# A change to a kernel

A Trainium2 kernel in raw Bass. Each change is traced through the code before it is run; then its result is given, and at the end why.

## The inputs

From the reference program:

~~~python
D_MODEL = 1024
BATCH = 1
SEQ = 1024
DEPTH = 1
DEC_BATCH = 1
DEC_SEQ = 64
PAST_LEN = 1024
CHUNK = 64
QUERY_BLOCK = 128
MIX_WIDTH = D_MODEL
RET_HEADS = 4
RET_HEAD_DIM = MIX_WIDTH // 2 // RET_HEADS
RET_WIDTH = RET_HEADS * RET_HEAD_DIM
RET_ROPE_THETA = 10000.0
ATT_HEADS = 8
ATT_HEAD_DIM = (MIX_WIDTH - RET_WIDTH) // ATT_HEADS
ATT_WIDTH = ATT_HEADS * ATT_HEAD_DIM
ATT_KV_HEADS = 2
ATT_ROT_DIM = ATT_HEAD_DIM // 4
ATT_ROPE_THETA = 500000.0
IDX_HEADS = 8
IDX_DIM = 64
IDX_ROT_DIM = IDX_DIM // 4
MAX_TOPK = 256
NORM_EPS = 1e-6
SPLIT_SIZES = (RET_WIDTH, RET_WIDTH, RET_WIDTH, RET_WIDTH,
               ATT_WIDTH, ATT_KV_HEADS * ATT_HEAD_DIM, ATT_KV_HEADS * ATT_HEAD_DIM, ATT_WIDTH,
               IDX_HEADS * IDX_DIM, IDX_DIM, IDX_HEADS)
D_IN = sum(SPLIT_SIZES)
SPLIT_POINTS = tuple(sum(SPLIT_SIZES[:i + 1]) for i in range(len(SPLIT_SIZES) - 1))
kernel_name = "hybrid_retention_dsa_stream_step"
_drawn_inputs = setup_inputs
def setup_inputs(seed: int = 0) -> dict:
    key = jax.random.key(seed)
    ks = jax.random.split(key, 11)
    f32 = jnp.float32
    return {
        'x_prompt': jax.random.normal(ks[0], (BATCH, SEQ, D_MODEL), f32),
        'x_sample': jax.random.normal(ks[1], (DEC_BATCH, DEC_SEQ, D_MODEL), f32),
        'state_ret': 0.05 * jax.random.normal(ks[2], (DEPTH, DEC_BATCH, RET_HEADS, RET_HEAD_DIM, RET_HEAD_DIM), f32),
        'cache_k': jax.random.normal(ks[3], (DEPTH, DEC_BATCH, PAST_LEN, ATT_KV_HEADS, ATT_HEAD_DIM), f32),
        'cache_v': jax.random.normal(ks[4], (DEPTH, DEC_BATCH, PAST_LEN, ATT_KV_HEADS, ATT_HEAD_DIM), f32),
        'cache_kidx': jax.random.normal(ks[5], (DEPTH, DEC_BATCH, PAST_LEN, IDX_DIM), f32),
        'norm_g': 1.0 + 0.05 * jax.random.normal(ks[6], (DEPTH, D_MODEL), f32),
        'w_in': jax.random.normal(ks[7], (DEPTH, D_MODEL, D_IN), f32) * (D_MODEL ** -0.5),
        'ret_gn_g': 1.0 + 0.05 * jax.random.normal(ks[8], (DEPTH, RET_WIDTH), f32),
        'w_out': jax.random.normal(ks[9], (DEPTH, MIX_WIDTH, D_MODEL), f32) * (MIX_WIDTH ** -0.5),
        'final_g': 1.0 + 0.05 * jax.random.normal(ks[10], (D_MODEL,), f32),
    }
def setup_inputs(seed=0):
    import zlib
    import numpy as np
    out = dict(_drawn_inputs(seed))
    spreads = {}
    factors = {'ret_gn_g': 3.006, 'cache_k': 2.672}
    for name, (base, spread) in spreads.items():
        noise = np.random.default_rng([zlib.crc32(name.encode()), seed]).standard_normal(out[name].shape)
        drawn = base * np.exp(spread * noise) if base else spread * noise
        out[name] = __import__('jax').numpy.asarray(drawn.astype(out[name].dtype))
    for name, factor in factors.items():
        out[name] = (out[name] * factor).astype(out[name].dtype)
    return out
~~~

## The kernel

This version passes the check below. Parts that the changes do not touch are left out, as marked.

~~~python
from contextlib import ExitStack
from math import erf, sqrt
import numpy as np
import concourse.bass as bass
from concourse import mybir
F32 = mybir.dt.float32
F32R = mybir.dt.float32r
BF16 = mybir.dt.bfloat16
ALU = mybir.AluOpType
ACT = mybir.ActivationFunctionType
AX_X = mybir.AxisListType.X
P = 128
D = 1024
KD = D // P
SEQ, DEC, PAST = 1024, 64, 1024
CHUNK = 64
NT = SEQ // P
TILES = NT + 1
SAMPLE = NT
RH, RD = 4, 128
AH, HD, KVH = 8, 64, 2
IH = 8
# ... lines 23 to 26 left out
BW = 512
# ... lines 28 to 56 left out
    order, last, exps = scores(0) + scores(1) + [("exp", 0, 0)], None, 1
# ... lines 58 to 99 left out
PRODUCTS = 3 * KD
# ... lines 101 to 103 left out
    before = done = AHEAD.get(t, 0)
# ... lines 105 to 129 left out
def constants():
# ... lines 131 to 145 left out
    first = (m < DEC) & (n < 2 * DEC)
# ... lines 147 to 171 left out
def hybrid_stream_step(nc, x_prompt, x_sample, state_ret, cache_k, cache_v, cache_kidx, norm_g, w_in,
# ... lines 173 to 184 left out
    k_out, v_out = (a.rearrange("t h d -> t (h d)") for a in (k_out, v_out))
    ks_out, vs_out, is_out = (a[0, 0] for a in (k_s, v_s, kidx_s))
# ... lines 187 to 193 stand in the diff
            size = int(np.prod(shape[1:])) * (2 if dt == BF16 else 4)
            where = place if at is None else at
            t = nc.alloc_sbuf_tensor_at(name, shape, dt, offset=where[0])
            where[0] += (size + 31) // 32 * 32
            return t
        SLOTS = 4
        where_slots, w_bytes = place[0], KD * BW * 4
        w_hi = [sb(f"w_hi{s}", [P, KD, BW], F32R) for s in range(SLOTS)]
        w_lo = [sb(f"w_lo{s}", [P, KD, BW], F32R) for s in range(SLOTS)]
        EARLY = 4
        at = [where_slots + (SLOTS - 1) * w_bytes]
        early = [sb(f"early{g}", [P, EARLY, BW], at=at) for g in range(2)]
        at = [where_slots + (2 * SLOTS - 1) * w_bytes]
# ... lines 207 to 214 left out
        rope_t = sb("rope_t", [P, TILES, 2 * ROT])
# ... lines 216 to 218 left out
        group_sq = sb("group_sq", [P, 4])
        rstd = sb("rstd", [P, 4])
# ... lines 221 to 229 stand in the diff
        kiT_hi, kiT_lo = (sb(f"kiT_{x}", [P, NK], F32R) for x in ("hi", "lo"))
        v_sb = sb("v_sb", [P, TILES, KVH * HD])
# ... lines 232 to 255 left out
        at = [phase_start]
        rq_row, rk_row, rv_row = (sb(f"{x}_row", [P, RH, RD], at=at) for x in ("rq", "rk", "rv"))
        rtmp = sb("rtmp", [P, RH, RD], at=at)
# ... lines 259 to 261 left out
        state = sb("state", [P, RH, RD], at=at)
        dec_t, start_t, dec_s = (sb(n, [P, RH, P], at=at) for n in ("dec_t", "start_t", "dec_s"))
        ro = sb("ro", [P, RH, RD], at=at)
        gn_t = sb("gn_t", [P, BW], at=at)
        rot_r = sb("rot_r", [P, 4, RD // 2], at=at)
        gate = sb("gate", [P, D], at=at)
# ... lines 268 to 275 stand in the diff
        bank = [ctx.enter_context(nc.psum_tensor(f"bank{b}", [P, BW], F32)) for b in range(NB)]
        filled = [ctx.enter_context(nc.semaphore(f"filled{b}")) for b in range(NB)]
        drained = [ctx.enter_context(nc.semaphore(f"drained{b}")) for b in range(NB)]
        def sem(name):
            return ctx.enter_context(nc.semaphore(name))
# ... lines 281 to 293 left out
        xn_ready = sem("xn_ready")
        xT_stored = sem("xT_stored")
# ... lines 296 to 301 stand in the diff
        q_roped = sem("q_roped")
        kv_roped = sem("kv_roped")
# ... lines 304 to 325 left out
        ro_stored = sem("ro_stored")
# ... lines 327 to 336 left out
        use = {}
        turn = [0]
        def take(key, b=None):
# ... lines 340 to 396 left out
        def of(key):
            return bank[bank_use(key)[0]]
        def wait_filled(eng, key):
            b, n = bank_use(key)
            eng.wait_ge(filled[b], n + 1)
        def wait_drained(eng, key):
            b, n = bank_use(key)
            eng.wait_ge(drained[b], n + 1)
        def wait_free(eng, key):
            b, n = bank_use(key)
            if not (isinstance(n, int) and n == 0):
                eng.wait_ge(drained[b], n)
        def fills(key):
            return filled[bank_use(key)[0]], 1
# ... lines 411 to 426 left out
        def hi_no(s, phase, t):
            if isinstance(t, int) and (s, phase, t) in hi_at:
                return hi_at[s, phase, t]
            return hi_o + int(s[-1]) + 2 * t + 1
# ... lines 431 to 454 left out
        def half_rows(a):
            return slice(a * HD, (a + 1) * HD)
# ... lines 457 to 468 left out
            return 1 + t if what == "y" else t
        def power_no(what, t):
# ... lines 471 to 476 stand in the diff
        def slot_items(slot, what):
            return [(slot, what, k) for k in range(KD)]
        items = (slot_items(0, "iq") + slot_items(1, "kv") + slot_items(2, "aq") + slot_items(3, "rq")
                 + [(None, "ci", b) for b in range(2)]
                 + slot_items(0, "rk") + slot_items(2, "rv") + slot_items(1, "rg")
                 + slot_items(3, "ag") + slot_items(0, "wo0") + slot_items(2, "wo1"))
        COLS = {"iq": [(C_IQ, 0, BW)], "kv": [(C_IK, 0, HD), (C_AK, HD, 2 * KVH * HD), (C_IW, HD + 2 * KVH * HD, IH)],
# ... lines 484 to 490 left out
        def staged_at(i):
            slot, w, _ = items[i]
# ... lines 493 to 500 left out
        for slot, w, k in items:
# ... lines 502 to 506 left out
        SLOT = {w: slot for slot, w, _ in items}
        WIDTH = {w: sum(c[2] for c in COLS[w]) for w in COLS}
# ... lines 509 to 516 left out
        def _(sp):
            def load(i):
                slot, w, k = items[i]
# ... lines 520 to 530 left out
                else:
                    rows = wo_rows if w.startswith("wo") else w_rows
                    for src, dst, n in COLS[w]:
                        sp.dma_start(buf[:, dst:dst + n], rows[:, k, src:src + n]).then_inc(done, 16)
            def load_early(w):
                for k in range(0, KD, EARLY):
# ... lines 537 to 543 left out
                    if i >= 4 * EARLY:
                        _, w2, k2 = items[i - 3 * EARLY - 1]
                        sp.wait_ge(w_split, split_no[w2, k2])
# ... lines 547 to 549 left out
            def load_x(t):
                wait_filled(sp, ("x1", "A", t - 1))
                for half in range(2):
                    src = xs if t == SAMPLE else xp[t * P + half * DEC:t * P + (half + 1) * DEC, :]
                    sp.dma_start(xin[half * DEC:(half + 1) * DEC, :], src).then_inc(x_in, 16)
            def load_cached_keys(g):
                wait_filled(sp, ("turn_ck", 0, 1) if g else ("x1", "A", SAMPLE))
                for to in range(2):
                    sp.dma_start(xin[:].rearrange("p (b a d) -> p b a d", a=2, d=HD)[:, :, to, :],
# ... lines 559 to 565 stand in the diff
                    if isinstance(t, int) and (phase, t) == ("R", 0):
                        if half == 0:
                            wait_filled(sp, ("aq", "A", SAMPLE))
                            sp.wait_ge(xT_stored, 16 * TILES)
                    elif half == 0:
                        sp.wait_ge(xT_half_used, spill_no(phase, t))
                    elif isinstance(t, int) and (phase, t) == ("O", 1):
# ... lines 573 to 584 stand in the diff
                    sp.wait_ge(y_stored, 32 * t)
                for half in range(2):
                    src = xp[bass.ds(t * P + half * DEC, DEC), :]
                    sp.dma_start(y_row[half * DEC:(half + 1) * DEC, :], src).then_inc(y_in, 16)
            def load_y_sample():
                sp.wait_ge(mixed_ready, 2 * TILES)
                for half in range(2):
                    sp.dma_start(gate[half * DEC:(half + 1) * DEC, :], xs).then_inc(y_last_in, 16)
# ... lines 593 to 636 left out
        def _(pe):
            def turn_x(t):
                pe.wait_ge(xn_ready, t + 1)
                for half in range(2):
                    key = (f"x{half}", "A", t)
                    wait_free(pe, key)
                    for j in range(4):
                        k = 4 * half + j
                        mm = pe.transpose(of(key)[:, j * P:(j + 1) * P], xin[:, k * P:(k + 1) * P], ident[:])
                    mm.then_inc(*fills(key))
            def product(key, slot, width, hi, lo, w=None, part=(0, PRODUCTS), x=None, last=False):
                if part[0] == 0:
                    wait_free(pe, key)
                out = of(key)[:, 0:width]
                for i in range(*part):
                    k, which = i // 3, i % 3
                    if x and which == 0 and k % 4 == 0:
                        if x[0] == "first":
                            pe.wait_ge(xT_0_in, 16)
                        elif x[0] == "spill":
                            pe.wait_ge(xT_in[k // 4], 16 * (x[1] + 1))
                        else:
                            wait_drained(pe, (f"{x[0]}{k // 4}", *x[1:]))
                    if w and which == 0:
                        pe.wait_ge(w_split, split_no[w, k])
                    mm = pe.matmul(out, (lo if which == 2 else hi)[:, k, :],
                                   (w_lo if which == 1 else w_hi)[slot][:, k, 0:width],
                                   start=(i == 0), stop=(i == PRODUCTS - 1))
                    if last and i == PRODUCTS // 2 - 1:
# ... lines 666 to 673 stand in the diff
                for j in range(n):
                    mm = pe.transpose(of(key)[:, j * P:(j + 1) * P], rows[:, j * P:(j + 1) * P], ident[:])
                mm.then_inc(*fills(key))
            def turn_heads(key, row, heads):
                wait_free(pe, key)
                for j, h in enumerate(heads):
                    mm = pe.transpose(of(key)[:, j * P:(j + 1) * P], row[:, h].rearrange("p a d -> p (a d)"), ident[:])
                mm.then_inc(*fills(key))
# ... lines 682 to 739 left out
            def attend(t):
# ... lines 741 to 743 left out
                for kind, h, n in attention_order(t):
# ... lines 745 to 765 left out
                    else:
# ... lines 767 to 771 left out
                        for j, (blk, rows) in enumerate(groups_of(t)[n]):
                            last = blk == len([1 for g in groups_of(t) for _ in g]) - 1
                            mm = pe.matmul(of(("attended", t))[:, h * HD:(h + 1) * HD],
# ... lines 775 to 798 left out
            def retain(t, st, ahead, first=False):
# ... lines 800 to 808 left out
                for h in range(RH):
                    mm = pe.matmul(of(key)[:, h * P:(h + 1) * P], rkT[:, h, :], rqT[:, h, :], start=True, stop=True)
# ... lines 811 to 815 left out
                for h in range(RH):
                    mm = pe.matmul(of(key)[:, h * RD:(h + 1) * RD], kd_row[:, h, :], rv_row[:, h, :],
                                   start=True, stop=True)
                mm.then_inc(*fills(key))
# ... lines 820 to 825 left out
                else:
                    wait_drained(pe, ("kv", "R", t - 1))
                wait_drained(pe, ("scores", "R", t))
                key = ("out", "R", t)
                wait_free(pe, key)
                for h in range(RH):
                    out = of(key)[:, h * RD:(h + 1) * RD]
                    pe.matmul(out, rqdT[:, h, :], st[:, h, :], start=True, stop=False)
                    mm = pe.matmul(out, rsT[:, h, :], rv_row[:, h, :], start=False, stop=True)
# ... lines 835 to 840 stand in the diff
                retain(t, state, (lambda: project_r("q", t + 1), lambda: project_r("k", t + 1),
                                  lambda: project_r("v", t + 1)), first)
# ... lines 843 to 857 stand in the diff
            retain(SAMPLE, state_s, (lambda: gate_r(0, True), lambda: None, lambda: gate_a(0, True)))
            def turn_mixed(t):
                for half in range(2):
                    pe.wait_ge(mixed_ready, 2 * t + half + 1)
                    turn_rows((f"turn{half}", "O", t), mixed[:, half * BW:(half + 1) * BW], 4)
            def out_tile(t, first=False, gates=True, t_last=False):
                if gates:
                    gate_r(t + 1)
# ... lines 866 to 871 stand in the diff
                        turn_mixed(SAMPLE)
            out_tile(0, first=True)
            with pe.Fori(1, NT - 1) as t:
                out_tile(t)
            out_tile(NT - 1, t_last=True)
            out_tile(SAMPLE, gates=False)
        @block.scalar
        def _(act):
# ... lines 880 to 889 left out
            def hi(key, dst, src=None):
                wait_filled(act, key)
                act.copy(dst, of(key)[:] if src is None else src).then_inc(hi_ready, 1)
# ... lines 893 to 895 left out
            def square_x(t):
                act.wait_ge(x_in, 32 * (t + 1))
                act.activation(probs[1][:, 0:D], xin[:], ACT.Square, accum_out=x_sq[:, 0:1]).then_inc(x_squared, 1)
# ... lines 899 to 904 left out
            def hi_cached_keys(g):
                for half in range(2):
                    key = ("turn_ck", g, half)
                    wait_filled(act, key)
                    ins = act.copy(kT_hi[:, g, half * BW:(half + 1) * BW], of(key)[:])
                ins.then_inc(hi_ready, 1)
            def hi_x(t):
# ... lines 912 to 918 stand in the diff
                elif name == "aq":
                    key = ("aq", "A", t)
# ... lines 921 to 923 left out
                    act.copy(aq_row[:].rearrange("p h d -> p (h d)"), of(key)[:]).then_inc(*drains(key))
                elif name == "iq":
# ... lines 926 to 929 left out
                    act.copy(q_row[:].rearrange("p h d -> p (h d)"), of(key)[:]).then_inc(*drains(key))
                elif name == "kv":
# ... lines 932 to 937 left out
                    act.copy(iw_row[:], of(key)[:, 5 * HD:KVW]).then_inc(rowed, 1)
# ... lines 939 to 957 left out
            def attend(t):
                for kind, h, g in copy_order(t):
# ... lines 960 to 967 left out
                    elif kind == "turn":
# ... lines 969 to 974 left out
                        if full:
                            ins = act.copy(pT[n % 2][:, 0:len(full), :],
# ... lines 977 to 1008 left out
            for t in range(TILES):
# ... lines 1010 to 1022 left out
                if searched(t):
                    n = keys_of(t)
                    if t == SAMPLE:
                        for c, (a, b) in enumerate(chunks_of(t)):
                            wait_filled(act, ("fold", c))
                            act.copy(idx[:, a:b], of(("fold", c))[:, 0:b - a]).then_inc(*drains(("fold", c)))
# ... lines 1029 to 1042 left out
                if t + 2 < TILES:
                    square_x(t + 2)
                if 2 <= t <= 5:
# ... lines 1046 to 1051 stand in the diff
                if not (isinstance(t, int) and t == 0):
                    wait_filled(act, ("out", "R", t - 1))
                act.copy(rv_row[:].rearrange("p h d -> p (h d)"), of(key)[:]).then_inc(*drains(key))
            def turned(t):
                key = ("turn_q", "R", t)
                wait_filled(act, key)
                act.copy(rqT[:].rearrange("p h d -> p (h d)"), of(key)[:]).then_inc(*drains(key))
                key = ("turn_k", "R", t)
                wait_filled(act, key)
                act.copy(rkT[:].rearrange("p h d -> p (h d)"), of(key)[:]).then_inc(*drains(key))
            def square(t):
                key = ("out", "R", t)
                wait_filled(act, key)
                if not (isinstance(t, int) and t == 0):
                    act.wait_ge(ro_stored, 16 * t)
                for h in range(RH):
                    ins = act.activation(ro[:, h, :], of(key)[:, h * RD:(h + 1) * RD], ACT.Square,
                                         accum_out=group_sq[:, h:h + 1])
                ins.then_inc(squared, 1)
# ... lines 1071 to 1078 left out
            for k in range(6, KD):
                round_w("rg", k)
            with act.Fori(1, NT - 1) as t:
                turned(t)
# ... lines 1083 to 1091 stand in the diff
            turned(SAMPLE)
            for k in range(6, KD):
                round_w("ag", k)
            for k in range(4):
                round_w("wo0", k)
            def gates(t):
                for half, name in enumerate(("rg", "ag")):
                    key = (name, "O", t)
                    wait_filled(act, key)
                    if not (isinstance(t, int) and t == 0):
                        act.wait_ge(mixed_ready, 2 * t - 1 + half)
                    act.activation(gate[:, half * BW:(half + 1) * BW], of(key)[:], ACT.Silu)\
# ... lines 1104 to 1110 stand in the diff
                round_w("wo0", k)
            hi_mixed(0)
# ... lines 1113 to 1123 stand in the diff
                i = item_no[w, k]
                dve.wait_ge(w_rounded, split_no[w, k])
                g = ones8 if w.startswith("wo") else g_in
                dve.scalar_tensor_tensor(
                    out=w_lo[SLOT[w]][:, k, 0:WIDTH[w]], in0=raw(i)[:, 0:WIDTH[w]],
# ... lines 1129 to 1133 left out
            def mean_square(no):
# ... lines 1135 to 1138 left out
                dve.scalar_tensor_tensor(out=mean2[:], in0=parts[:, :, 2], scalar=4.0 / D, in1=mean2[:],
                                         op0=ALU.mult, op1=ALU.add).then_inc(stat_done, 1)
                dve.wait_ge(stat_done, STAT * no + 3)
                dve.tensor_reduce(mean_sq[:, 0:1], mean2[:], AX_X, ALU.add).then_inc(stat_done, 1)
# ... lines 1143 to 1153 left out
            def lo(key, hi_index, dst, hi, src=None):
                dve.wait_ge(hi_ready, hi_index)
                dve.tensor_tensor(dst, of(key)[:] if src is None else src, hi.bitcast(F32), ALU.subtract)\
                   .then_inc(*drains(key))
            def lo_queries(name, t, dst):
                key = (name, "A", t)
                for a in range(2):
                    dve.wait_ge(hi_ready, hi_no(f"{name}{a}", "A", t))
                    ins = dve.tensor_tensor(packed(t, dst, a, half_rows(1 - a)), turned_heads(t, key, a),
                                            packed(t, dst, a, half_rows(a)).bitcast(F32), ALU.subtract)
                ins.then_inc(*drains(key))
# ... lines 1165 to 1167 left out
            def lo_cached_keys(g):
                dve.wait_ge(hi_ready, hi_no(f"ck{g}", "A", SAMPLE))
                for half in range(2):
                    c = slice(half * BW, (half + 1) * BW)
                    key = ("turn_ck", g, half)
                    dve.tensor_tensor(kT_lo[:, g, c], of(key)[:], kT_hi[:, g, c].bitcast(F32), ALU.subtract)\
                       .then_inc(*drains(key))
# ... lines 1175 to 1182 stand in the diff
                ins.then_inc(topk_step, 1)
                dve.wait_ge(topk_step, steps[0])
            def add_index(t):
                dve.wait_ge(kv_roped, t + 1)
                for kind, h, c in index_order(t):
# ... lines 1188 to 1194 left out
                    if h == 0:
                        ins = dve.tensor_scalar(idx[:, a:b], of(key)[:, 0:b - a], iw_s[:, 0:1], None, ALU.mult)
                    else:
                        wait_drained(dve, ("index", h - 1, c, t))
                        ins = dve.scalar_tensor_tensor(out=idx[:, a:b], in0=of(key)[:, 0:b - a],
# ... lines 1200 to 1337 left out
            for t in range(TILES):
# ... lines 1339 to 1341 left out
                else:
                    between("turn", 1)
                    choose(0)
                lo_queries("turn_aq", t, aqT)
                if 2 <= t <= 5:
                    for k in range(2 * t - 4, 2 * t - 2):
# ... lines 1348 to 1356 stand in the diff
                dve.tensor_tensor(row[:].rearrange("p h (a d) -> p (h a) d", a=2),
                                  of(key)[:].rearrange("p (g d) -> p g d", d=half), both, ALU.mult)
                tm = rtmp[:].rearrange("p h (a d) -> p h a d", a=2)
                ro_ = row[:].rearrange("p h (a d) -> p h a d", a=2)
                for a in range(2):
                    ins = dve.tensor_tensor(tm[:, :, a, :], x[:, :, 1 - a, :], sin.broadcast_to([P, RH, half]), ALU.mult)
                ins.then_inc(*drains(key))
                wait_drained(dve, key)
                dve.tensor_tensor(ro_[:, :, 0, :], ro_[:, :, 0, :], tm[:, :, 0, :], ALU.subtract)
                dve.tensor_tensor(ro_[:, :, 1, :], ro_[:, :, 1, :], tm[:, :, 1, :], ALU.add).then_inc(ready, 1)
            def rotate_q(t):
                dve.wait_ge(rot_in, 16 * (t + 1))
                if not (isinstance(t, int) and t == 0):
                    wait_filled(dve, ("turn_q", "R", t - 1))
                    dve.wait_ge(rk_ready, t)
                rotate(t, "q", rq_row, 0, rq_ready)
            def rotate_k(t):
                if not (isinstance(t, int) and t == 0):
                    wait_filled(dve, ("turn_k", "R", t - 1))
# ... lines 1376 to 1385 left out
            def retain(t, st, length):
# ... lines 1387 to 1389 left out
                for h in range(RH):
                    ins = dve.scalar_tensor_tensor(out=st[:, h, :], in0=st[:, h, :],
# ... lines 1392 to 1398 left out
                for h in range(RH):
                    ins = dve.scalar_tensor_tensor(out=ro[:, h, :], in0=of(key)[:, h * RD:(h + 1) * RD],
# ... lines 1401 to 1403 left out
            def retain_tile(t):
                rotate_q(t + 1)
                decay_scores(t, dec_t)
                rotate_k(t + 1)
                retain(t, state, P)
# ... lines 1409 to 1424 left out
            with dve.Fori(1, NT - 1) as t:
                retain_tile(t)
            rotate_q(SAMPLE)
            decay_scores(NT - 1, dec_t)
            rotate_k(SAMPLE)
# ... lines 1430 to 1435 stand in the diff
            for k in range(6, KD):
                split_w("ag", k)
            for k in range(4):
                split_w("wo0", k)
            retain(SAMPLE, state_s, DEC)
            def mix(t):
                dve.wait_ge(mix_in, 32 * (t + 1))
                for half_, name in enumerate(("rg", "ag")):
                    s = slice(half_ * BW, (half_ + 1) * BW)
                    wait_drained(dve, (name, "O", t))
                    dve.tensor_tensor(mixed[:, s], mixed[:, s], gate[:, s], ALU.mult).then_inc(mixed_ready, 1)
# ... lines 1447 to 1454 stand in the diff
                else:
                    dve.wait_ge(y_in, 32 * (t + 1))
                for half_ in range(2):
# ... lines 1458 to 1465 stand in the diff
                dve.wait_ge(rstd_ready, power_no("y", t) + 1)
                for half_ in range(2):
                    s = slice(half_ * BW, (half_ + 1) * BW)
                    dve.scalar_tensor_tensor(out=row[:, s], in0=row[:, s], scalar=rstd[:, 0:1], in1=fg_t[:, s],
# ... lines 1470 to 1479 left out
            for k in range(KD):
                split_w("wo1", k)
            mix(1)
            output(0)
# ... lines 1484 to 1489 stand in the diff
            output(SAMPLE, gate)
        @block.gpsimd
        def _(pool):
# ... lines 1493 to 1499 left out
            def step(ins):
                steps[0] += 1
                ins.then_inc(rope_step, 1)
                pool.wait_ge(rope_step, steps[0])
            def rotate(rows, heads, t):
# ... lines 1505 to 1509 left out
                for s in range(2):
                    sin = rope_t[:, t, ROT + s * h2:ROT + (s + 1) * h2].unsqueeze(1).broadcast_to([P, heads, h2])
                    ins = pool.tensor_tensor(b[:, :, s * h2:(s + 1) * h2], x[:, :, (1 - s) * h2:(2 - s) * h2], sin,
# ... lines 1513 to 1528 left out
            def rotate_kv(t):
                pool.wait_ge(rowed, t + 1)
                ins = rotate(kv_row[:].rearrange("p h a d -> p (h a) d"), 2 * (1 + KVH), t)
# ... lines 1532 to 1535 left out
                if t == SAMPLE:
                    w = iw_row[:].rearrange("p (j a) -> p a j", a=2)
                    for a in range(2):
                        r = slice(a * DEC, (a + 1) * DEC)
                        ins = pool.tensor_scalar(iw_s[r, 0:IH // 2], w[r, a, :], scale, None, ALU.mult)
                else:
                    ins = pool.tensor_scalar(iw_s[:], iw_row[:], scale, None, ALU.mult)
# ... lines 1543 to 1546 left out
                rows = slice(t * P, t * P + n) if t != SAMPLE else slice(0, DEC)
# ... lines 1548 to 1569 left out
            def store_attended(t):
# ... lines 1571 to 1574 left out
                for copy in range(2):
                    rows = att_mem[t * P + copy * DEC:t * P + (copy + 1) * DEC, :]
# ... lines 1577 to 1609 left out
            for dst, src in ((dec_t, decay), (start_t, from_start)):
                pool.dma_start(dst[:].rearrange("p h n -> p (h n)"), src).then_inc(r_early_in, 16)
            wait_drained(pool, ("turn_aq", "A", SAMPLE))
            pool.dma_start(fg_t[:], fg_row.broadcast_to([P, D])).then_inc(fg_in, 16)
# ... lines 1614 to 1618 left out
            def decay_rows(t, col):
                pool.wait_ge(rk_ready, t + 1)
                if not (isinstance(t, int) and t == 0):
                    wait_filled(pool, ("kv", "R", t - 1))
                pool.tensor_tensor(kd_row[:], rk_row[:], cst[:, col:col + RH].unsqueeze(2).broadcast_to([P, RH, RD]),
                                   ALU.mult).then_inc(kd_ready, 1)
            def decay_queries(t):
                wait_drained(pool, ("turn_q", "R", t))
                if not (isinstance(t, int) and t == 0):
                    wait_filled(pool, ("out", "R", t - 1))
# ... lines 1629 to 1634 stand in the diff
                decay_queries(t)
                decay_rows(t + 1, 0)
                load_angles(t + 2)
                power(power_no("retained", t), 4)
                store_ro(t)
# ... lines 1640 to 1649 left out
            wait_drained(pool, ("kv", "R", NT - 1))
            pool.dma_start(ret_p[0, 0].rearrange("h d e -> d h e"), state[:]).then_inc(state_stored, 16)
            decay_queries(SAMPLE)
            def load_mix(t):
                rows = bass.ds(t * P, P)
                pool.dma_start(mixed[:, 0:BW], ret_mem[rows, :]).then_inc(mix_in, 16)
                pool.dma_start(mixed[:, BW:D], att_mem[rows, :]).then_inc(mix_in, 16)
            def finish(t, more=True):
                if more:
                    wait_filled(pool, ("turn1", "O", t))
                    load_mix(t + 1)
                power(power_no("y", t), 1)
                for half in range(2):
                    s = slice(half * BW, (half + 1) * BW)
                    pool.wait_ge(y_ready, 2 * t + half + 1)
                    if isinstance(t, int) and t == SAMPLE:
                        pool.dma_start(y_sample[0, :, s], gate[0:DEC, s]).then_inc(y_stored, 16)
                    else:
                        pool.dma_start(y_prompt[0, bass.ds(t * P, P), s], y_row[:, s]).then_inc(y_stored, 16)
            pool.wait_ge(ro_stored, 16 * NT)
            load_mix(0)
            power(power_no("retained", SAMPLE), 4)
            store_ro(SAMPLE)
            wait_drained(pool, ("kv", "R", SAMPLE))
            pool.dma_start(ret_s[0, 0].rearrange("h d e -> d h e"), state_s[:]).then_inc(state_stored, 16)
# ... lines 1675 to 1681 stand in the diff
            pool.wait_ge(state_stored, 32)
            pool.wait_ge(kv_stored, 48 * TILES)
_INS = ["x_prompt", "x_sample", "state_ret", "cache_k", "cache_v", "cache_kidx", "norm_g", "w_in", "ret_gn_g",
        "w_out", "final_g"]
_OUTS = [(1, SEQ, D), (1, DEC, D), (1, 1, RH, RD, RD), (1, 1, SEQ, KVH, HD), (1, 1, SEQ, KVH, HD), (1, 1, SEQ, HD),
# ... lines 1687 to 1702 left out
~~~

## The check

Each version is built for the chip and then run in the instruction-level simulator with its race detector on. The run must end, and the outputs must be finite and agree with the reference within bounds. A version can fail by a data race, a semaphore race, a deadlock, NaN or inf, wrong values, a read of memory that it has not written, or a refusal by the build. The simulator fills memory that was never written with NaN and refuses most reads of bytes that still belong to an earlier tile.

## Change 1, to the kernel above

~~~diff
--- before.py
+++ after.py
@@ -187,7 +187,7 @@
     ks_out, vs_out = (a.rearrange("t h d -> t (h d)") for a in (ks_out, vs_out))
     att_mem = nc.dram_tensor("attended", (TILES * P, BW), F32).ap()
     ret_mem = nc.dram_tensor("retained", (TILES * P, BW), F32).ap()
-    xT_mem = nc.dram_tensor("turned_x", (TILES * P, 2, D), F32).ap()
+    xT_mem = nc.dram_tensor("turned_x", (TILES * P, 2 * D), F32).ap()
     with ExitStack() as ctx:
         place = [(nc.sbuf_base + 63) // 32 * 32]
         def sb(name, shape, dt=F32, at=None):
@@ -221,9 +221,9 @@
         x_sq = sb("x_sq", [P, 2])
         x_rstd = sb("x_rstd", [P, 1])
         xin = sb("xin", [P, D])
-        xT = sb("xT", [P, 2, KD, P], F32R)
-        xT_hi, xT_lo = xT[:, 0], xT[:, 1]
-        xT_raw = xT[:].bitcast(F32).rearrange("p a k n -> p a (k n)")
+        xT = sb("xT", [P, KD, 2, P], F32R)
+        xT_hi, xT_lo = xT[:, :, 0, :], xT[:, :, 1, :]
+        xT_raw = xT[:].bitcast(F32).rearrange("p k a n -> p (k a n)")
         phase_start = place[0]
         NK = PAST + DEC
         kT_hi, kT_lo = (sb(f"kT_{x}", [P, KVH, NK], F32R) for x in ("hi", "lo"))
@@ -268,8 +268,9 @@
         mixed = sb("mixed", [P, D], at=at)
         fg_t = sb("fg_t", [P, D], at=at)
         at_x = list(at)
-        mT_hi, mT_lo = (sb(f"mT_{x}", [P, KD, P], F32R, at=at) for x in ("hi", "lo"))
-        xT_0 = sb("xT_0", [P, 2, KD, P], F32R, at=at_x)
+        mT = sb("mT", [P, KD, 2, P], F32R, at=at)
+        mT_hi, mT_lo = mT[:, :, 0, :], mT[:, :, 1, :]
+        xT_0 = sb("xT_0", [P, KD, 2, P], F32R, at=at_x)
         y_row = sb("y_row", [P, D], at=at)
         state_s = sb("state_s", [P, RH, RD], at=at)
         assert at[0] <= nc.sbuf_usable_end, at[0]
@@ -296,6 +297,8 @@
         xT_in = [sem(f"xT_in{half}") for half in range(2)]
         xT_half_used = sem("xT_half_used")
         xT_0_in = sem("xT_0_in")
+        swapped = sem("swapped")
+        united = sem("united")
         hi_ready = sem("hi_ready")
         rowed = sem("rowed")
         rope_step = sem("rope_step")
@@ -471,6 +474,8 @@
             return {"A": 0, "retained": 1, "y": 1 + TILES}[what] + t
         def spill_no(phase, t):
             return t + (TILES - 1 if phase == "O" else 0)
+        united_no = {key: n + 1 for n, key in enumerate(
+            [(name, "R", SAMPLE) for name in "qkv"] + [(name, "O", SAMPLE) for name in ("rg", "ag", "y0", "y1")])}
         R_EARLY = 16 * 2
         R_CONSTS = 16 * 3
         AO_STORES = 16 * (NT + 4)
@@ -559,7 +564,7 @@
                                  kc[:, :, g * HD:(g + 1) * HD]).then_inc(ck_in, 16)
             def store_turned(t):
                 wait_drained(sp, ("x1", "A", t))
-                sp.dma_start(xT_mem[t * P:(t + 1) * P, :, :], xT_raw)\
+                sp.dma_start(xT_mem[t * P:(t + 1) * P, :], xT_raw)\
                   .then_inc(xT_stored, 16)
             def load_turned(phase, t):
                 for half in range(2):
@@ -573,12 +578,11 @@
                         wait_filled(sp, ("v", "R", SAMPLE))
                     else:
                         wait_filled(sp, ("v" if phase == "R" else "ag", phase, t - 1))
-                    s = slice(half * BW, (half + 1) * BW)
-                    sp.dma_start(xT_raw[:, :, s],
-                                 xT_mem[bass.ds(t * P, P), :, s]).then_inc(xT_in[half], 16)
+                    s = slice(half * D, (half + 1) * D)
+                    sp.dma_start(xT_raw[:, s], xT_mem[bass.ds(t * P, P), s]).then_inc(xT_in[half], 16)
             def load_first_gated():
                 sp.wait_ge(ao_stored, AO_STORES)
-                sp.dma_start(xT_0[:].bitcast(F32).rearrange("p a k n -> p a (k n)"), xT_mem[0:P, :, :])\
+                sp.dma_start(xT_0[:].bitcast(F32).rearrange("p k a n -> p (k a n)"), xT_mem[0:P, :])\
                   .then_inc(xT_0_in, 16)
             def load_y(t):
                 if not (isinstance(t, int) and t == 0):
@@ -666,8 +670,23 @@
                         mm.then_inc(xT_half_used, 1)
                 if part[1] == PRODUCTS:
                     mm.then_inc(*fills(key))
+            def product_sample(key, slot, rows, x=None, last=False):
+                wait_free(pe, key)
+                for k in range(KD):
+                    if x and k % 4 == 0:
+                        if x[0] == "spill":
+                            pe.wait_ge(xT_in[k // 4], 16 * (x[1] + 1))
+                        else:
+                            wait_drained(pe, (f"{x[0]}{k // 4}", *x[1:]))
+                    both = rows[:, k].rearrange("p a n -> p (a n)")[:, DEC:DEC + P]
+                    for which, w in enumerate((w_hi, w_lo)):
+                        mm = pe.matmul(of(key)[:], both, w[slot][:, k, :], start=(k == 0 and which == 0),
+                                       stop=(k == KD - 1 and which == 1))
+                    if last and k == KD // 2 - 1:
+                        mm.then_inc(xT_half_used, 1)
+                mm.then_inc(*fills(key))
             def project(name, w, phase, t, first, part=(0, PRODUCTS), x=None, last=False, of_x=xT):
-                product((name, phase, t), SLOT[w], WIDTH[w], of_x[:, 0], of_x[:, 1], w if first else None, part, x,
+                product((name, phase, t), SLOT[w], WIDTH[w], of_x[:, :, 0, :], of_x[:, :, 1, :], w if first else None, part, x,
                         last)
             def turn_rows(key, rows, n):
                 wait_free(pe, key)
@@ -835,6 +854,10 @@
                 mm.then_inc(*fills(key))
                 ahead[2]()
             def project_r(name, t, first=False):
+                if isinstance(t, int) and t == SAMPLE:
+                    product_sample((name, "R", t), SLOT[f"r{name}"], xT,
+                                   ("spill", spill_no("R", t)) if name == "q" else None, name == "v")
+                    return
                 project(name, f"r{name}", "R", t, first, x=("spill", spill_no("R", t)) if name == "q" else None,
                         last=(name == "v"))
             def retain_tile(t, first=False):
@@ -843,15 +866,20 @@
             for name in "qkv":
                 project_r(name, 0, True)
             retain_tile(0, True)
-            with pe.Fori(1, NT) as t:
+            with pe.Fori(1, NT - 1) as t:
                 retain_tile(t)
+            retain_tile(NT - 1)
             def gate_r(t, first=False):
-                if first:
+                if isinstance(t, int) and t == SAMPLE:
+                    product_sample(("rg", "O", t), SLOT["rg"], xT, ("spill", spill_no("O", t)))
+                elif first:
                     project("rg", "rg", "O", t, True, x=("first",), of_x=xT_0)
                 else:
                     project("rg", "rg", "O", t, False, x=("spill", spill_no("O", t)))
             def gate_a(t, first=False):
-                if first:
+                if isinstance(t, int) and t == SAMPLE:
+                    product_sample(("ag", "O", t), SLOT["ag"], xT)
+                elif first:
                     project("ag", "ag", "O", t, True, of_x=xT_0)
                 else:
                     project("ag", "ag", "O", t, False, last=True)
@@ -866,6 +894,10 @@
                     turn_mixed(t)
                     gate_a(t + 1)
                 for half in range(2):
+                    if not gates:
+                        product_sample((f"y{half}", "O", t), SLOT[f"wo{half}"], mT,
+                                       ("turn", "O", t) if half == 0 else None)
+                        continue
                     product((f"y{half}", "O", t), SLOT[f"wo{half}"], BW, mT_hi, mT_lo,
                             f"wo{half}" if first else None, x=("turn", "O", t) if half == 0 else None)
                     if t_last and half == 0:
@@ -912,7 +944,8 @@
                 if t:
                     act.wait_ge(xT_stored, 16 * t)
                 for half in range(2):
-                    hi((f"x{half}", "A", t), xT_hi[:, 4 * half:4 * half + 4, :].rearrange("p k n -> p (k n)"))
+                    key = (f"x{half}", "A", t)
+                    hi(key, xT_hi[:, 4 * half:4 * half + 4, :], of(key)[:].rearrange("p (k n) -> p k n", n=P))
             def between(name, t):
                 if name == "x":
                     hi_x(t)
@@ -1046,6 +1079,13 @@
                     for k in range(2 * t - 4, 2 * t - 2):
                         round_w("rq", k)
             attend(SAMPLE)
+            def swap(key, dst, tops=(0, 1)):
+                wait_filled(act, key)
+                if united_no[key] > 1:
+                    act.wait_ge(united, united_no[key] - 1)
+                for a in tops:
+                    ins = act.copy(dst[half_rows(a), :], of(key)[half_rows(1 - a), :])
+                ins.then_inc(swapped, 1)
             def retained(t):
                 key = ("v", "R", t)
                 wait_filled(act, key)
@@ -1083,9 +1123,13 @@
                 square(t)
                 retained(t + 1)
             turned(NT - 1)
+            swap(("q", "R", SAMPLE), gate[:, 0:BW])
             for k in range(3):
                 round_w("ag", k)
+            swap(("k", "R", SAMPLE), gate[:, 0:BW])
             square(NT - 1)
+            swap(("v", "R", SAMPLE), gate[:, 0:BW])
+            act.wait_ge(united, united_no["v", "R", SAMPLE])
             retained(SAMPLE)
             for k in range(3, 6):
                 round_w("ag", k)
@@ -1104,7 +1148,8 @@
                        .then_inc(*drains(key))
             def hi_mixed(t):
                 for half in range(2):
-                    hi((f"turn{half}", "O", t), mT_hi[:, 4 * half:4 * half + 4, :].rearrange("p k n -> p (k n)"))
+                    key = (f"turn{half}", "O", t)
+                    hi(key, mT_hi[:, 4 * half:4 * half + 4, :], of(key)[:].rearrange("p (k n) -> p k n", n=P))
             square(SAMPLE)
             gates(0)
             for k in range(4, KD):
@@ -1113,11 +1158,18 @@
             for k in range(KD):
                 round_w("wo1", k)
             gates(1)
-            with act.Fori(1, NT) as t:
+            with act.Fori(1, NT - 1) as t:
                 hi_mixed(t)
                 gates(t + 1)
+            hi_mixed(NT - 1)
+            for name in ("rg", "ag"):
+                swap((name, "O", SAMPLE), rtmp[:].rearrange("p h d -> p (h d)"))
+            act.wait_ge(united, united_no["ag", "O", SAMPLE])
+            gates(SAMPLE)
             wait_filled(act, ("y1", "O", NT - 1))
             hi_mixed(SAMPLE)
+            for half in range(2):
+                swap((f"y{half}", "O", SAMPLE), (rq_row, rk_row)[half][:].rearrange("p h d -> p (h d)"), (0,))
         @block.vector
         def _(dve):
             def split_w(w, k):
@@ -1175,8 +1227,9 @@
             def lo_x(t):
                 for half in range(2):
                     s = slice(4 * half, 4 * half + 4)
-                    lo((f"x{half}", "A", t), hi_no(f"x{half}", "A", t),
-                       xT_lo[:, s, :].rearrange("p k n -> p (k n)"), xT_hi[:, s, :].rearrange("p k n -> p (k n)"))
+                    key = (f"x{half}", "A", t)
+                    lo(key, hi_no(f"x{half}", "A", t), xT_lo[:, s, :], xT_hi[:, s, :],
+                       of(key)[:].rearrange("p (k n) -> p k n", n=P))
             steps = [0]
             def step(ins):
                 steps[0] += 1
@@ -1348,9 +1401,15 @@
                         split_w("rq", k)
             attend(SAMPLE)
             half = RD // 2
+            def unite(key, part):
+                dve.wait_ge(swapped, united_no[key])
+                dve.tensor_tensor(of(key)[:], of(key)[:], part, ALU.add).then_inc(united, 1)
+                dve.wait_ge(united, united_no[key])
             def rotate(t, name, row, table, ready):
                 key = (name, "R", t)
                 wait_filled(dve, key)
+                if isinstance(t, int) and t == SAMPLE:
+                    unite(key, gate[:, 0:BW])
                 sin = rot_r[:, table + 1, :].unsqueeze(1)
                 x = of(key)[:].rearrange("p (h a d) -> p h a d", a=2, d=half)
                 both = rot_r[:, table, :].unsqueeze(1).broadcast_to([P, 2 * RH, half])
@@ -1430,6 +1489,7 @@
             for k in range(3):
                 split_w("ag", k)
             retain(NT - 1, state, P)
+            unite(("v", "R", SAMPLE), gate[:, 0:BW])
             for k in range(3, 6):
                 split_w("ag", k)
             decay_scores(SAMPLE, dec_s)
@@ -1447,8 +1507,9 @@
             def lo_mixed(t):
                 for half_ in range(2):
                     s = slice(4 * half_, 4 * half_ + 4)
-                    lo((f"turn{half_}", "O", t), hi_no(f"turn{half_}", "O", t),
-                       mT_lo[:, s, :].rearrange("p k n -> p (k n)"), mT_hi[:, s, :].rearrange("p k n -> p (k n)"))
+                    key = (f"turn{half_}", "O", t)
+                    lo(key, hi_no(f"turn{half_}", "O", t), mT_lo[:, s, :], mT_hi[:, s, :],
+                       of(key)[:].rearrange("p (k n) -> p k n", n=P))
             def output(t, row=y_row):
                 if row is gate:
                     dve.wait_ge(y_last_in, 32)
@@ -1458,8 +1519,15 @@
                     s = slice(half_ * BW, (half_ + 1) * BW)
                     key = (f"y{half_}", "O", t)
                     wait_filled(dve, key)
+                    if row is gate:
+                        dve.wait_ge(swapped, united_no[key])
                     dve.tensor_tensor(row[:, s], of(key)[:], row[:, s], ALU.add).then_inc(*drains(key))
                     wait_drained(dve, key)
+                    if row is gate:
+                        dve.tensor_tensor(row[0:DEC, s], row[0:DEC, s],
+                                          (rq_row, rk_row)[half_][0:DEC].rearrange("p h d -> p (h d)"), ALU.add)\
+                           .then_inc(united, 1)
+                        dve.wait_ge(united, united_no[key])
                     ins = half_stats(row, half_)
                 ins.then_inc(stat_done, 1)
                 mean_square(stat_no("y", t))
@@ -1484,6 +1552,8 @@
             with dve.Fori(1, NT - 1) as t:
                 out_tile(t)
             lo_mixed(NT - 1)
+            for name in ("rg", "ag"):
+                unite((name, "O", SAMPLE), rtmp[:].rearrange("p h d -> p (h d)"))
             mix(SAMPLE)
             lo_mixed(SAMPLE)
             output(NT - 1)
@@ -1629,6 +1699,11 @@
                 pool.tensor_tensor(rqdT[:], rqT[:], start_t[:], ALU.mult).then_inc(rqd_ready, 1)
             def store_ro(t):
                 wait_drained(pool, ("out", "R", t))
+                if isinstance(t, int) and t == SAMPLE:
+                    for half in range(2):
+                        pool.dma_start(ret_mem[t * P + half * DEC:t * P + (half + 1) * DEC, :],
+                                       ro[0:DEC].rearrange("p h d -> p (h d)")).then_inc(ro_stored, 16)
+                    return
                 pool.dma_start(ret_mem[bass.ds(t * P, P), :], ro[:].rearrange("p h d -> p (h d)"))\
                     .then_inc(ro_stored, 16)
             def retain_tile(t):
@@ -1675,7 +1750,7 @@
             finish(0)
             with pool.Fori(1, NT - 1) as t:
                 finish(t)
-            pool.wait_ge(ro_stored, 16 * TILES)
+            pool.wait_ge(ro_stored, 16 * (TILES + 1))
             finish(NT - 1)
             finish(SAMPLE, more=False)
             pool.wait_ge(y_stored, 32 * TILES)
~~~

### Trace

1. The diff, in order.
- `xT_mem` becomes (1152, 2048). `xT`, `xT_0` and the new `mT` become [P, KD, 2, P]. Their hi/lo views are strided.
- New semaphores `swapped` and `united`. `united_no` is q 1, k 2, v 3, rg 4, ag 5, y0 6, y1 7.
- Spill store, reload and first gated load follow the new layout.
- PE: `product_sample` for q, k, v, rg, ag, y0, y1 of SAMPLE. The retain loop becomes Fori(1, 7) plus `retain_tile(7)`.
- ACT: hi copies reshaped, `swap` added, and the O loop peeled.
- DVE: lo copies reshaped, `unite` added, and `output(SAMPLE)` gains a second add.
- Pool: two `ro` stores for SAMPLE. The final count becomes 16 * (TILES + 1).

2. Layout. Each k holds 128 hi then 128 lo floats, 256 in all. Half 0 of the reload is columns 0:1024, which is k 0..3; half 1 is k 4..7. `product` waits `xT_in[k // 4]`, which matches. `mT` takes 8 * 2 * 128 * 4 = 8192 bytes, the same as two 4096-byte tensors before, so `y_row` and `state_s` keep their offsets and `xT_0` still covers the same bytes.

3. Is the algebra of `product_sample` right? `[:, DEC:DEC + P]` takes columns 64..191, which are hi of columns 64..127 and lo of 0..63. `load_x` puts `xs` in both halves, so both name the same 64 tokens. Output rows 0..63 hold hi*(w_hi + w_lo), rows 64..127 hold lo*(w_hi + w_lo). Their sum is the product plus the tiny lo*lo term. start is set only at k=0, which=0, and the width is 512 fp32, one bank.

4. `mT` needs the same duplication. Attended rows are stored for `copy in range(2)`. `ro` now goes from `ro[0:DEC]` to both halves. Gate rows: `swap` writes dst rows 0..63 from bank rows 64..127 and the reverse, so `unite` computes a+b and b+a, bitwise equal. Both halves of `mixed` agree.

5. Counts of `xT_half_used`. v of tiles 0..7 gives 8, and v of SAMPLE gives the ninth at k == 3 of `product_sample` (`last` is `name == "v"`). The reload (O,1) waits spill_no 9. ag of tiles 1..7 gives 10..16, and (O,8) waits 16. ag of SAMPLE no longer increments, but no later reload waits for 17. The `fills` call ends each product once.

6. `ro_stored`: eight tiles give 128, two sample stores give 160 = 16 * 10 = 16 * (TILES + 1). `square(8)` waits 128 and `load_mix(0)` waits 128. Both sample stores come after that pool wait and after `squared` for SAMPLE, so neither can fill those thresholds. The combined wait asks for the full 160. An intermediate count is not used.

7. Could ACT and DVE meet in one bank during a swap? The Trainium skill's PSUM page makes any two engines in one bank and quadrant a collision. For q: ACT waits filled, reads, increments `swapped` to 1. DVE `unite` waits `swapped` >= 1, writes PSUM, waits `united` >= 1, then rotates. For v, DVE waits 3, adds, and ACT holds at `united` >= 3 before `retained(SAMPLE)` reads the bank. Gates do the same with 5. The same-engine read after write is fenced by `dve.wait_ge(united, ...)`; a wait or an explicit drain is needed, since the automatic DRAIN after each DVE op does not make it safe. `unite` has one PSUM input and one SBUF input, and a 4-byte PSUM output. All legal.

8. Reuse of `gate[:, 0:BW]`: swap k waits `united` >= 1 and swap v waits >= 2, so the earlier add has read it. `gates(0)` follows `united` >= 3 in ACT order. `rtmp` serves rg and ag with waits 3 and 4; its last rotation readers precede those DVE increments.

9. Deadlock around the R tail. ACT: `turned(7)`, swap q, round ag 0..2, swap k, `square(7)`, swap v. DVE: `rotate_q(8)` needs swap q; `decay_scores(7)`; `rotate_k(8)` needs swap k; split ag 0..2; `retain(7)`; unite v. PE emits q8 and k8 before out 7 and v8 after it, and scores 7 needs only `turned(7)`, ahead of swap q. The kd chain needs `rk_ready`, which does not depend on `square(7)` because swap k stands before it.
One question remains: can rounding ag 2 need a split of ag 0? That would close a cycle, as the split now stands behind swap k. The staging waits of `load` and `round_w` are left out. Groups of three on both engines suggest at least three staging places, and nothing printed shows fewer.

10. O tail. ACT: `hi_mixed(7)`, swap rg, swap ag, wait 5, `gates(8)`, which waits `mixed_ready` 15 and 16 from mix(7). DVE: `lo_mixed(7)`, two unites, `mix(8)`. PE: rg8, turn 7, ag8, y0 of 7, turn 8, y1 of 7. No arc returns. The trips 1..6 plus tile 7 cover what Fori(1, 8) did.

11. Sample output. swap y0 waits `united` >= 5, y1 waits >= 6. DVE waits `swapped` 6 or 7 before it touches the bank, adds all rows, waits drained, then adds `rq_row[0:64]` or `rk_row[0:64]`. Both SBUF inputs start at partition 0. Rows 64..127 of `gate` carry a finite partial value and are never stored: `gate[0:DEC, s]`. `rq_row` and `rk_row` had their last PE and pool readers before out of SAMPLE, which the y products follow. `load_y_sample` waits `mixed_ready` 18, after the gate reads.

12. Is the earlier first write of `gate` safe against phase A bytes beneath it? It previously followed rg of tile 0, hence `xT_0_in` and `ao_stored`. Now swap q of SAMPLE writes it earlier. PE, DVE and ACT reads of phase A are ordered by q8 filled and by the seven preceding tiles. A DMA reading an attended row under `gate` would be the exception; that buffer's placement is left out, so no race can be claimed.

13. New APs: `act.copy` and the lo subtraction use matching [P, 4, 128] shapes; bitcast keeps 4 bytes. The ACT copy from PSUM row 64 to SBUF row 0 spans 64 rows at quadrant starts. `rows[:, k]` merges contiguous (a n). Two more semaphores are a small growth.

14. Weighing: layout, counts, duplication and hand-offs all close. The riskiest new access is the DVE write into the bank ACT has just read, closed by `dve.wait_ge(swapped, united_no[key])`. The residual doubts are unseen staging depth and what lies under `gate`. The forecast is a pass.

Verdict before the run: it passes the check (chance of passing: 79 in 100).

### Result

The version passed the check.

## Why change 1 passed

A near version failed with a data race:

~~~text
PsumBankConflict: PSUM bank conflict (core 0): Activation READ(bank7) and the earlier DVE READ(bank7) both use PSUM bank 7, partitions 64-95, and nothing orders them: the earlier instruction is DVE instruction #1129 and engine Activation is only synchronized with DVE instructions through #1119.
Prior Instruction I-7590 : DVE TensorTensor wait:S[filled7]>=35 out=[dt.float32@gate_120_set:[[1024, 128], [1, 512]]] in=[dt.float32@bank7_set:[[512, 128], [1, 512]], dt.float32@gate_120_set:[[1024, 128], [1, 512]]] op=AluOpType.add  update:S[drained7]++1
[cut]
~~~

From that version to this one:

~~~diff
--- before.py
+++ after.py
@@ -1520,8 +1520,9 @@
                     key = (f"y{half_}", "O", t)
                     wait_filled(dve, key)
+                    if row is gate:
+                        dve.wait_ge(swapped, united_no[key])
                     dve.tensor_tensor(row[:, s], of(key)[:], row[:, s], ALU.add).then_inc(*drains(key))
                     wait_drained(dve, key)
                     if row is gate:
-                        dve.wait_ge(swapped, united_no[key])
                         dve.tensor_tensor(row[0:DEC, s], row[0:DEC, s],
                                           (rq_row, rk_row)[half_][0:DEC].rearrange("p h d -> p (h d)"), ALU.add)\
@@ -1699,4 +1700,9 @@
             def store_ro(t):
                 wait_drained(pool, ("out", "R", t))
+                if isinstance(t, int) and t == SAMPLE:
+                    for half in range(2):
+                        pool.dma_start(ret_mem[t * P + half * DEC:t * P + (half + 1) * DEC, :],
+                                       ro[0:DEC].rearrange("p h d -> p (h d)")).then_inc(ro_stored, 16)
+                    return
                 pool.dma_start(ret_mem[bass.ds(t * P, P), :], ro[:].rearrange("p h d -> p (h d)"))\
                     .then_inc(ro_stored, 16)
@@ -1745,5 +1751,5 @@
             with pool.Fori(1, NT - 1) as t:
                 finish(t)
-            pool.wait_ge(ro_stored, 16 * TILES)
+            pool.wait_ge(ro_stored, 16 * (TILES + 1))
             finish(NT - 1)
             finish(SAMPLE, more=False)
~~~

The easiest place to break is `output(SAMPLE, gate)`. The bank of `y0` or `y1` has two readers: ACT's `swap` copies rows 64..127 to `rq_row` or `rk_row`, and DVE adds all 128 rows into `gate`. Both wait for `filled`, which does not order them against each other. This version puts `dve.wait_ge(swapped, united_no[key])` ahead of the first add, so ACT has finished reading before DVE starts.

The near version had that wait after the add, where it protected only the second add's SBUF operand. The message shows this pair: DVE TensorTensor I-7590, waiting only on `S[filled7]>=35`, reads bank7 into `gate_120` and updates `drained7`. An unordered Activation READ uses partitions 64-95, likely the `act.copy` in `swap`, since the message does not print that instruction. ACT's own wait, `united_no[key] - 1`, covers an earlier DVE step and not this add.

The deciding rule is in the message and on the Trainium skill's PSUM page: two engines in one bank and quadrant must be ordered, reads against reads included. The page measured ScalarE-read with VectorE-read raising `PSUM_COLLISION` on a chip; this kernel's chip behaviour is not run. The `unite` uses already place the `swapped` wait before DVE touches the bank.

The trace in hindsight. The forecast was right. Step 11 decided it: "DVE waits `swapped` 6 or 7 before it touches the bank", which is exactly the order the near version lacked; step 7 gave the rule and the same order in `unite`. The recounts hold: 16 * 10 = 160, `xT_half_used` 9 and 16, `mixed_ready` 15, 16 and 18, `united` waits 5 and 6. Step 9 rested on left-out staging waits, and step 12 on the left-out placement of phase A buffers; the pass settles both doubts for the simulator only. Step 14 named the write in `unite` as riskiest, while the run exposed the first read in `output`, guarded by the same line.

To carry over. When a second engine is given a read of a PSUM bank and quadrant that another engine already reads, check that a wait orders the two before the later one's first access, not only before the use of the copied data.
